# S5 parameter slots widened from four to five, and the Pool engine's chunk preparation loop reordered

A Trainium2 kernel in raw Bass, reviewed for correctness before it was run.

## The reference

~~~python
import math
import jax, jax.numpy as jnp
from jax import lax
import numpy as np
D_MODEL = 2048
BATCH = 1
SEQ = 256
DEPTH = 2
CHUNK = 64
EPS = 1e-6
D_MIX = D_MODEL
D_LRU = D_MIX // 2
LRU_BLOCKS = 16
LRU_BLOCK = D_LRU // LRU_BLOCKS
CONV_WIDTH = 4
LRU_C = 8.0
HEAD_DIM = 64
N_Q_HEADS = (D_MIX - D_LRU) // HEAD_DIM
N_KV_HEADS = 2
Q_PER_KV = N_Q_HEADS // N_KV_HEADS
Q_DIM = N_Q_HEADS * HEAD_DIM
KV_DIM = N_KV_HEADS * HEAD_DIM
IN_COLS = 2 * D_LRU + Q_DIM + 2 * KV_DIM
WINDOW = 128
WINDOW_CHUNKS = WINDOW // CHUNK
S5_GROUP = 16
S5_GROUPS = D_MODEL // S5_GROUP
S5_STATE = 64
D_FF = 4 * D_MODEL
N_EVEN = (DEPTH + 1) // 2
N_ODD = DEPTH // 2
NEG_INF = -1e30
kernel_name = "hybrid_rglru_swa_sink_s5_trunk"
def rmsnorm(x, g):
    xf = x.astype(jnp.float32)
    y = xf * lax.rsqrt(jnp.mean(xf * xf, axis=-1, keepdims=True) + EPS) * g.astype(jnp.float32)
    return y.astype(x.dtype)
def _linear_combine(c1, c2):
    a1, b1 = c1
    a2, b2 = c2
    return a1 * a2, a2 * b1 + b2
def causal_depthwise_conv(x, w, b):
    L = x.shape[1]
    xp = jnp.pad(x, ((0, 0), (CONV_WIDTH - 1, 0), (0, 0)))
    y = b + xp[:, 0:L] * w[0]
    for k in range(1, CONV_WIDTH):
        y = y + xp[:, k:k + L] * w[k]
    return y
def rg_lru(x, w_a, b_a, w_x, b_x, lam):
    B_, L, _ = x.shape
    xf = x.astype(jnp.float32)
    xb = xf.reshape(B_, L, LRU_BLOCKS, LRU_BLOCK)
    r = jax.nn.sigmoid(jnp.einsum('blhi,hij->blhj', xb, w_a.astype(jnp.float32)).reshape(B_, L, D_LRU)
                       + b_a.astype(jnp.float32))
    i = jax.nn.sigmoid(jnp.einsum('blhi,hij->blhj', xb, w_x.astype(jnp.float32)).reshape(B_, L, D_LRU)
                       + b_x.astype(jnp.float32))
    log_a = -LRU_C * r * jax.nn.softplus(-lam.astype(jnp.float32))
    a = jnp.exp(log_a)
    u = jnp.sqrt(-jnp.expm1(2.0 * log_a)) * (i * xf)
    _, h = lax.associative_scan(_linear_combine, (a, u), axis=1)
    return h
def swa_sink_attention(q, k, v, q_gain, k_gain, sinks):
    B_, L = q.shape[:2]
    n_chunks = L // CHUNK
    q = rmsnorm(q.astype(jnp.float32), q_gain)
    k = rmsnorm(k.astype(jnp.float32), k_gain)
    v = v.astype(jnp.float32)
    qc = q.reshape(B_, n_chunks, CHUNK, N_KV_HEADS, Q_PER_KV, HEAD_DIM)
    def band(t):
        t = t.reshape(B_, n_chunks, CHUNK, N_KV_HEADS, HEAD_DIM)
        tp = jnp.pad(t, ((0, 0), (WINDOW_CHUNKS - 1, 0), (0, 0), (0, 0), (0, 0)))
        return jnp.concatenate([tp[:, s:s + n_chunks] for s in range(WINDOW_CHUNKS)], axis=2)
    kb, vb = band(k), band(v)
    chunk_idx = jnp.arange(n_chunks)[:, None]
    key_slot = jnp.arange(WINDOW_CHUNKS * CHUNK)[None, :] // CHUNK
    valid = chunk_idx >= (WINDOW_CHUNKS - 1 - key_slot)
    scores = jnp.einsum('bnqkgd,bnjkd->bnkgqj', qc, kb) * (HEAD_DIM ** -0.5)
    scores = jnp.where(valid[None, :, None, None, None, :], scores, NEG_INF)
    sink = sinks.astype(jnp.float32).reshape(N_KV_HEADS, Q_PER_KV)[None, None, :, :, None, None]
    m = jnp.maximum(jnp.max(scores, axis=-1, keepdims=True), sink)
    p = jnp.exp(scores - m)
    denom = jnp.sum(p, axis=-1, keepdims=True) + jnp.exp(sink - m)
    o = jnp.einsum('bnkgqj,bnjkd->bnqkgd', p / denom, vb)
    return o.reshape(B_, L, Q_DIM)
def s5_grouped(u, lam_re, lam_im, log_step, b_re, b_im, c_re, c_im, d_skip):
    B_, L, _ = u.shape
    uf = u.astype(jnp.float32).reshape(B_, L, S5_GROUPS, S5_GROUP)
    lam = lax.complex(lam_re.astype(jnp.float32), lam_im.astype(jnp.float32))
    step = jnp.exp(log_step.astype(jnp.float32))[:, None]
    lam_bar = jnp.exp(lam * step)
    b = lax.complex(b_re.astype(jnp.float32), b_im.astype(jnp.float32))
    b_bar = ((lam_bar - 1.0) / lam)[:, :, None] * b
    bu = jnp.einsum('blgh,gph->blgp', uf.astype(jnp.complex64), b_bar)
    a = jnp.broadcast_to(lam_bar, bu.shape)
    _, h = lax.associative_scan(_linear_combine, (a, bu), axis=1)
    c = lax.complex(c_re.astype(jnp.float32), c_im.astype(jnp.float32))
    y = jnp.real(jnp.einsum('blgp,ghp->blgh', h, c)) \
        + d_skip.astype(jnp.float32).reshape(S5_GROUPS, S5_GROUP) * uf
    return y.reshape(B_, L, D_MODEL)
def setup_inputs(seed: int = 0) -> dict:
    key = jax.random.key(seed)
    ks = jax.random.split(key, 32)
    f32 = jnp.float32
    nrm = lambda k, shape, s: jax.random.normal(k, shape, f32) * s
    x = jax.random.normal(ks[0], (BATCH, SEQ, D_MODEL), f32)
    mix_norm_e = 1.0 + nrm(ks[1], (N_EVEN, D_MODEL), 0.02)
    w_in_e = nrm(ks[2], (N_EVEN, D_MODEL, IN_COLS), D_MODEL ** -0.5)
    conv_w = nrm(ks[3], (N_EVEN, CONV_WIDTH, D_LRU), CONV_WIDTH ** -0.5)
    conv_b = nrm(ks[4], (N_EVEN, D_LRU), 0.01)
    lru_wa = nrm(ks[5], (N_EVEN, LRU_BLOCKS, LRU_BLOCK, LRU_BLOCK), LRU_BLOCK ** -0.5)
    lru_ba = nrm(ks[6], (N_EVEN, D_LRU), 0.01)
    lru_wx = nrm(ks[7], (N_EVEN, LRU_BLOCKS, LRU_BLOCK, LRU_BLOCK), LRU_BLOCK ** -0.5)
    lru_bx = nrm(ks[8], (N_EVEN, D_LRU), 0.01)
    a_pow = jax.random.uniform(ks[9], (N_EVEN, D_LRU), f32, 0.9, 0.999)
    s = a_pow ** (1.0 / LRU_C)
    lru_lambda = jnp.log(s) - jnp.log1p(-s)
    q_gain = 1.0 + nrm(ks[10], (N_EVEN, HEAD_DIM), 0.02)
    k_gain = 1.0 + nrm(ks[11], (N_EVEN, HEAD_DIM), 0.02)
    sinks = nrm(ks[12], (N_EVEN, N_Q_HEADS), 0.5)
    w_out_e = nrm(ks[13], (N_EVEN, D_MIX, D_MODEL), D_MIX ** -0.5)
    mix_norm_o = 1.0 + nrm(ks[14], (N_ODD, D_MODEL), 0.02)
    n_idx = jnp.broadcast_to(jnp.arange(S5_STATE, dtype=f32), (N_ODD, S5_GROUPS, S5_STATE))
    s5_lam_re = -0.5 + nrm(ks[15], (N_ODD, S5_GROUPS, S5_STATE), 0.01)
    s5_lam_im = jnp.pi * n_idx + nrm(ks[16], (N_ODD, S5_GROUPS, S5_STATE), 0.01)
    s5_log_step = jax.random.uniform(ks[17], (N_ODD, S5_GROUPS), f32, math.log(1e-3), math.log(1e-1))
    s5_b_re = nrm(ks[18], (N_ODD, S5_GROUPS, S5_STATE, S5_GROUP), (2 * S5_GROUP) ** -0.5)
    s5_b_im = nrm(ks[19], (N_ODD, S5_GROUPS, S5_STATE, S5_GROUP), (2 * S5_GROUP) ** -0.5)
    s5_c_re = nrm(ks[20], (N_ODD, S5_GROUPS, S5_GROUP, S5_STATE), 0.5)
    s5_c_im = nrm(ks[21], (N_ODD, S5_GROUPS, S5_GROUP, S5_STATE), 0.5)
    s5_d = nrm(ks[22], (N_ODD, D_MODEL), 1.0)
    w_glu = nrm(ks[23], (N_ODD, D_MODEL, 2 * D_MODEL), D_MODEL ** -0.5)
    ffn_norm = 1.0 + nrm(ks[24], (DEPTH, D_MODEL), 0.02)
    w_up = nrm(ks[25], (DEPTH, D_MODEL, D_FF), D_MODEL ** -0.5)
    w_down = nrm(ks[26], (DEPTH, D_FF, D_MODEL), D_FF ** -0.5)
    return {"x": x, "mix_norm_e": mix_norm_e, "w_in_e": w_in_e, "conv_w": conv_w, "conv_b": conv_b,
            "lru_wa": lru_wa, "lru_ba": lru_ba, "lru_wx": lru_wx, "lru_bx": lru_bx,
            "lru_lambda": lru_lambda, "q_gain": q_gain, "k_gain": k_gain, "sinks": sinks,
            "w_out_e": w_out_e, "mix_norm_o": mix_norm_o, "s5_lam_re": s5_lam_re,
            "s5_lam_im": s5_lam_im, "s5_log_step": s5_log_step, "s5_b_re": s5_b_re,
            "s5_b_im": s5_b_im, "s5_c_re": s5_c_re, "s5_c_im": s5_c_im, "s5_d": s5_d,
            "w_glu": w_glu, "ffn_norm": ffn_norm, "w_up": w_up, "w_down": w_down}
def reference(x, mix_norm_e, w_in_e, conv_w, conv_b, lru_wa, lru_ba, lru_wx, lru_bx, lru_lambda,
              q_gain, k_gain, sinks, w_out_e, mix_norm_o, s5_lam_re, s5_lam_im, s5_log_step,
              s5_b_re, s5_b_im, s5_c_re, s5_c_im, s5_d, w_glu, ffn_norm, w_up, w_down):
    B_, L, _ = x.shape
    split_at = [D_LRU, 2 * D_LRU, 2 * D_LRU + Q_DIM, 2 * D_LRU + Q_DIM + KV_DIM]
    for layer in range(DEPTH):
        j = layer // 2
        if layer % 2 == 0:
            h = rmsnorm(x, mix_norm_e[j])
            proj = h @ w_in_e[j]
            x_br, gate_br, q, k, v = jnp.split(proj, split_at, axis=-1)
            x_br = causal_depthwise_conv(x_br, conv_w[j], conv_b[j])
            y_lru = rg_lru(x_br, lru_wa[j], lru_ba[j], lru_wx[j], lru_bx[j], lru_lambda[j]) \
                * jax.nn.gelu(gate_br.astype(jnp.float32))
            y_att = swa_sink_attention(q.reshape(B_, L, N_Q_HEADS, HEAD_DIM),
                                       k.reshape(B_, L, N_KV_HEADS, HEAD_DIM),
                                       v.reshape(B_, L, N_KV_HEADS, HEAD_DIM),
                                       q_gain[j], k_gain[j], sinks[j])
            mixed = jnp.concatenate([y_lru, y_att], axis=-1).astype(x.dtype)
            x = x + mixed @ w_out_e[j]
        else:
            h = rmsnorm(x, mix_norm_o[j])
            y = s5_grouped(h, s5_lam_re[j], s5_lam_im[j], s5_log_step[j], s5_b_re[j], s5_b_im[j],
                           s5_c_re[j], s5_c_im[j], s5_d[j])
            g = jax.nn.gelu(y).astype(x.dtype) @ w_glu[j]
            val, gate = jnp.split(g, 2, axis=-1)
            x = x + val * jax.nn.sigmoid(gate)
        h = rmsnorm(x, ffn_norm[layer])
        x = x + jnp.square(jax.nn.relu(h @ w_up[layer])) @ w_down[layer]
    return x
_drawn_inputs = setup_inputs
def setup_inputs(seed=0):
    import zlib
    import numpy as np
    out = dict(_drawn_inputs(seed))
    spreads = {}
    factors = {'mix_norm_e': 6.058,
     'conv_b': 8.342,
     'lru_ba': 48.781,
     'lru_bx': 46.082,
     'q_gain': 8.0,
     'k_gain': 8.0,
     'sinks': 8.0,
     'mix_norm_o': 184.435,
     's5_lam_re': 200.0,
     'ffn_norm': 8.0}
    for name, (base, spread) in spreads.items():
        noise = np.random.default_rng([zlib.crc32(name.encode()), seed]).standard_normal(out[name].shape)
        drawn = base * np.exp(spread * noise) if base else spread * noise
        out[name] = __import__('jax').numpy.asarray(drawn.astype(out[name].dtype))
    for name, factor in factors.items():
        out[name] = (out[name] * factor).astype(out[name].dtype)
    return out
~~~

## The kernel before

This version passed the check below.

Parts that the change does not touch are left out, as marked.

~~~python
from contextlib import ExitStack, contextmanager
import math
import concourse.bass as bass
from concourse import mybir
F32 = mybir.dt.float32
F32R = mybir.dt.float32r
ACT = mybir.ActivationFunctionType
ALU = mybir.AluOpType
AX = mybir.AxisListType
P = 128
D = 2048
L = 256
KC = D // P
EPS = 1e-6
DL = D // 2
LC = DL // P
NKV = 2
NH = 2 * LC + NKV
HD = 64
CH = 64
NCH = L // CH
QKV0 = 2 * DL
LRU_C = 8.0
FF = 4 * D
QTR = FF // D
UK = 4
NU = KC // UK
TW = 2 * P
NT = 64
TPC = 4
SH = 16
CT = 4
NC4 = L // CT
NSLOT = 4
S_IN, S_OUT, S_DIR, S_COS, S_SIN, S_ALL = 0, 512, 1024, 1280, 1536, 2048
TWO_PI_INV = 1.0 / (2.0 * math.pi)
MAGIC = 1.5 * 2.0 ** 23
PI_HI = 6.28125
PI_MID = 0.0019350051879882812
PI_LO = 2.0 * math.pi - PI_HI - PI_MID
PI_CLAMP = 3.1415925
P_Q = 0
P_KV = P_Q + 4
P_XB = P_KV + 1
P_GT = P_XB + 4
P_OUT = P_GT + 4
P_MLP0 = P_OUT + 8
P_GLU = P_MLP0 + 16 * QTR
P_MLP1 = P_GLU + 16
SLOT_SUM, SLOT_ROOT, SLOT_INV, SLOT_WIDE, SLOT_Q = 1, 2, 3, 4, 5
ATT0 = 6
GATE0 = ATT0 + 2 * LC
G_MIX0, G_MIX1, G_FF0, G_FF1, C_D, C_CW, C_CB = 0, 16, 32, 48, 64, 80, 112
N_PCOL = 120
C_BA, C_BX, C_LAM, C_QG, C_KG = 0, 8, 16, 24, 25
N_PCOL2 = 26
N_PAR = 20
class Tally:
# ... lines 59 to 61 left out
    def value(self):
        return self.start + self.count
    def skip(self, n):
        self.count += n
# ... lines 66 to 77 left out
    seen = [t.seen for t, _ in per_trip]
    with eng.Fori(0, n) as i:
        for (t, k), at in zip(per_trip, entry):
            t.start, t.count = at + i * k, 0
        yield i
        for (t, k), was in zip(per_trip, seen):
            assert t.seen - was == k, (t.sem, t.seen - was, k)
    for (t, k), at, was in zip(per_trip, entry, seen):
        t.start, t.count, t.seen = at + n * k, 0, was + n * k
def trunk_kernel(nc, x, mix_norm_e, w_in_e, conv_w, conv_b, lru_wa, lru_ba, lru_wx, lru_bx, lru_lambda,
                 q_gain, k_gain, sinks, w_out_e, mix_norm_o, s5_lam_re, s5_lam_im, s5_log_step,
                 s5_b_re, s5_b_im, s5_c_re, s5_c_im, s5_d, w_glu, ffn_norm, w_up, w_down, out):
    w_in, w_out, w_gl = w_in_e[0], w_out_e[0], w_glu[0]
    ctx = ExitStack()
    with ctx:
        def sb(name, shape, dt=F32, on=ctx):
            return on.enter_context(nc.sbuf_tensor(name, shape, dt))
        def sem(name):
            return ctx.enter_context(nc.semaphore(name))
        par_d = nc.dram_tensor("s5_params", (KC, P, S_ALL), F32, kind="Internal").ap()
        u_d = nc.dram_tensor("s5_u", (KC, P, L), F32, kind="Internal").ap()
        y_d = nc.dram_tensor("s5_y_d", (KC, P, L), F32, kind="Internal").ap()
        xT = sb("xT", [P, KC, L])
        with ExitStack() as o:
            slot = sb("slot", [P, NSLOT, S_ALL], on=o)
        A1 = sb("A1", [P, KC, 2 * L], F32R)
        with ExitStack() as o:
            xc = sb("xc", [P, LC, L], on=o)
            lr = sb("lr", [P, LC, L], on=o)
            s5w = sb("s5w", [P, 20, NT], on=o)
            prow = sb("prow", [N_PCOL, P], on=o)
            prow2 = sb("prow2", [N_PCOL2, P], on=o)
            lrow = sb("lrow", [P, P], on=o)
            srow = sb("srow", [1, 2 * NT + 2 * LC], on=o)
        A2 = sb("A2", [P, KC, 2 * L], F32R)
        raw = sb("raw", [P, NU, UK, TW])
        Wh = sb("Wh", [P, NU, UK, TW], F32R)
        Wl = sb("Wl", [P, NU, UK, TW], F32R)
        with ExitStack() as o:
            xin = sb("xin", [P, 2, D], on=o)
        with ExitStack() as o:
            bc = sb("bc", [P, 2, 2, KC * HD], on=o)
            lamp = sb("lamp", [P, 2, NT, CT], on=o)
            ep = sb("ep", [P, 2, NT, CT], on=o)
            t4 = sb("t4", [P, 4, TPC, SH, CT], on=o)
            bp = sb("bp", [P, 2, 2, TPC, SH, CT], on=o)
            ct = sb("ct", [P, 2, 2, TPC, SH], on=o)
            stg = sb("stg", [P, 2, S_ALL], on=o)
            kx = sb("kx", [P, KC, TPC * SH], on=o)
            kd1 = sb("kd1", [P, 2, TPC, SH], on=o)
        with ExitStack() as o:
            us = sb("us", [P, KC, TPC, NC4], on=o)
            us2 = sb("us2", [P, 4, TPC, NC4], on=o)
            ab = sb("ab", [P, 2, 2, TPC, 2, NC4], on=o)
            zb = sb("zb", [P, 2, TPC, 2, NC4], on=o)
            pp = sb("pp", [P, 2, 2, TPC, 2, NC4 + 1], on=o)
            yb = sb("yb", [P, 2, TPC, NC4], on=o)
            yt = sb("yt", [P, 3, L], on=o)
            uc = sb("uc", [P, 2, 2, CT, NC4], on=o)
            rss = sb("rss", [P, NC4], on=o)
        with ExitStack() as o:
            lt = sb("lt", [P, LC, L], on=o)
        qT = sb("qT", [P, LC, L])
        kvT = sb("kvT", [P, 2, L])
        with ExitStack() as o:
            li = sb("li", [P, LC, L], on=o)
        xb = sb("xb", [P, LC, L + 3])
        gT = sb("gT", [P, LC, L])
        wax = sb("wax", [P, 2, LC, P])
        with ExitStack() as o:
            la = sb("la", [P, LC, L], on=o)
        pb = sb("pb", [P, 2, NCH, P])
        pt = sb("pt", [P, 2, NCH, P])
        kd = sb("kd", [P, NKV, L])
        vw = sb("vw", [P, 3, P])
        rsel = sb("rsel", [NH, NH, HD])
        cross = sb("cross", [P, 2, 2, L])
        sq = sb("sq", [P, 2, L])
        ss = sb("ss", [P, 2, L])
        rs = sb("rs", [P, L])
        nv = sb("nv", [P, L])
        nw = sb("nw", [P, L])
        xsq = sb("xsq", [P, 2])
        ident = sb("ident", [P, P])
        ones = sb("ones", [P, P])
        hsel = sb("hsel", [P, 34])
        pcol = sb("pcol", [P, N_PCOL])
        pcol2 = sb("pcol2", [P, N_PCOL2])
        lcol = sb("lcol", [P, 2, NT])
        scol = sb("scol", [P, NT + LC])
        rot1 = sb("rot1", [P, 2, NT])
        rot4 = sb("rot4", [P, 2, NT])
        rho = sb("rho", [P, NT])
        rho4 = sb("rho4", [P, NT])
        lam = sb("lam", [P, 2, NT])
        coef = sb("coef", [P, 2, NT])
        dcol = sb("dcol", [P, NT])
        idm = sb("idm", [P, SH])
        jm = sb("jm", [P, CT])
        ls = sb("ls", [P, 6, LC])
        am = sb("am", [P, 2, 6, NCH])
        ps = ctx.enter_context(nc.psum_tensor("ps", [P, 4, 512], F32))
        px = ctx.enter_context(nc.psum_tensor("px", [P, 4, 512], F32))
        x_loaded = [sem(f"x_loaded{i}") for i in range(4)]
        gain_loaded = sem("gain_loaded")
        x_copied = sem("x_copied")
        x_squares = sem("x_squares")
        gain_t = sem("gain_t")
# ... lines 186 to 190 left out
        bc_loaded = sem("bc_loaded")
        slot_loaded = [sem(f"slot_loaded{s}") for s in range(NSLOT)]
        stg_stored = [sem(f"stg_stored{s}") for s in range(2)]
        kd_stored = sem("kd_stored")
# ... lines 195 to 280 left out
        braw = bc[:, 0].rearrange("p k (j h) -> p k j h", h=SH)
        craw = bc[:, 1].rearrange("p k (c n) -> p k c n", c=KC)
        kshift = bc.rearrange("p w k (c n) -> p (w k) c n", c=KC)
        kdir = stg.rearrange("p b (c n) -> p (b c) n", n=TPC * HD)
        identg = ident.rearrange("p (t g h) -> p g t h", t=TPC, g=2)
        def steps_of(c):
            return slice(TPC * c, TPC * c + TPC)
        def win_bank():
            return px[:, 0, :]
        def ct_bank():
            return px[:, 2, 0:2 * HD].rearrange("p (k n) -> p k n", k=2)
        def k_bank():
            return px[:, 1, 0:HD].rearrange("p (t h) -> p t h", t=TPC)
        def v_bank():
            return px[:, 0, :].rearrange("p (t k n) -> p t k n", t=TPC, k=2)
        def y_bank():
            return px[:, 2, 0:L].rearrange("p (t n) -> p t n", t=TPC)
        def rho_bank():
            return px[:, 1, :].rearrange("p (t k n) -> p t k n", t=TPC, k=2)
        def g_bank():
            return px[:, 3, :].rearrange("p (t k n) -> p t k n", t=TPC, k=2)
        def glu_unit(u):
            s, h = divmod(u, 2)
            return s, (P_GLU + h) % 2
        def cos_of(c):
            return slot[:, c % NSLOT, S_COS:S_SIN].rearrange("p (t n) -> p t n", t=TPC).unsqueeze(2)\
                .to_broadcast([P, TPC, 2, NC4])
        def sin_of(c):
            return slot[:, c % NSLOT, S_SIN:S_ALL].rearrange("p (t k n) -> p t k n", t=TPC, k=2)
        root18 = pb[0:NH, 0].rearrange("p n q -> p (n q)")[:, 0:L]
        def squares_of(j, c):
            return pt[:, j % 2].rearrange("p n q -> p (n q)")[:, c * L:c * L + L]
        def wide_root(half):
            return px[:, half // 2, (half % 2) * L:(half % 2) * L + L]
        def out_before(j):
            return {6: range(5), 7: range(5, 6), 8: range(6, 8)}[j]
        def sum_bank(n):
            return px[:, 0 if n == 3 else 3, 0:L]
        def prepared_at(c):
            return 4 + 41 * c // 15
        def gain(col):
            return pcol[:, bass.ds(col, 1)]
        def double_pairs(eng, n_pairs, body, *per_pair, first=0, last=0):
            for j in range(first):
                body(j, j % 2)
            mid = (n_pairs - first - last) // 2
            if mid:
                with trips(eng, mid, *per_pair) as i:
                    body(i * 2 + first, 0)
                    body(i * 2 + (first + 1), 1)
            for j in range(n_pairs - last, n_pairs):
                body(j, j % 2)
        @block.sync
        def _(sp):
# ... lines 335 to 363 left out
            for u in range(NU, 2 * NU):
                load_first(u)
            load_pair(P_Q + 2, w_in, 0, 2 * TW + QKV0)
            sp.wait_ge(zeroed, 1)
            for k, w in enumerate((lru_wa, lru_wx)):
                for h in range(2):
                    half = slice(64 * h, 64 * h + 64)
                    sp.dma_start(wax[half, k, :, half],
                                  w[0].rearrange("(c h) i j -> h i c j", h=2)[h]).then_inc(wax_loaded, 16)
                load_pair(P_Q + 3 + k, w_in, 0, (3 + k) * TW + QKV0)
            with sp.Fori(0, 8) as j:
                load_pair(j + P_XB, w_in, 0, j * TW)
            for j in range(8):
                load_pair(P_OUT + j, w_out, 0, j * TW, turn=2)
            load_mlp(P_MLP0, 0, QTR - 1)
            g = P_MLP0 + 16 * (QTR - 1)
            with sp.Fori(0, 8) as j:
                load_pair(j + g, w_up[0], 0, j * TW + (QTR - 1) * D)
            for j in range(2):
                load_pair(g + 8 + j, w_down[0], (QTR - 1) * D, j * TW)
            sp.wait_ge(unit_done, (g + 8) * NU)
            def load_slot(c):
                if c >= NSLOT:
                    sp.wait_ge(s5_y, c - NSLOT + 1)
                sp.dma_start(slot[:, c % NSLOT, :], par_d[c]).then_inc(slot_loaded[c % NSLOT], 16)
            sp.wait_ge(kd_stored, 16)
            for j in range(2, 8):
                load_pair(g + 8 + j, w_down[0], (QTR - 1) * D, j * TW)
                if j - 2 < NSLOT:
                    load_slot(j - 2)
            def load_glu(u):
                s, h = divmod(u, 2)
                sp.wait_ge(lo_split, P_GLU * NU + u - NU + 1)
                src = w_gl[s * UK * P:(s + 1) * UK * P, h * D:h * D + TW]
                sp.dma_start(raw[:, u % NU], src.rearrange("(c p) n -> p c n", p=P)).then_inc(landed[u % NU], 16)
            def load_third(s):
                sp.wait_ge(lo_split, (P_GLU + 1) * NU + s + 1)
                src = w_gl[s * UK * P:(s + 1) * UK * P, TW:2 * TW]
                sp.dma_start(raw[:, s], src.rearrange("(c p) n -> p c n", p=P)).then_inc(landed[s], 16)
            for u in range(2 * NU):
                load_glu(u)
            for c in range(KC):
                sp.wait_ge(s5_ge, c + 1)
                sp.dma_start(y_d[c].rearrange("(t q) (j n) -> (q j) t n", t=TPC, j=CT), yb[:, c % 2])\
                    .then_inc(y_stored[c % 2], 16)
                if c + NSLOT < KC:
                    load_slot(c + NSLOT)
                sp.wait_ge(y_stored[c % 2], 16 * (c // 2 + 1))
                if c >= 3:
# ... lines 413 to 430 left out
        def _(pe):
            mm = nc.tensor.matmul
            pe.wait_ge(consts, 1)
            pe.wait_ge(gain_loaded, 16)
# ... lines 435 to 445 left out
            def first_unit(u):
# ... lines 447 to 449 left out
                for t in range(2):
                    for c in range(UK):
                        k = s * UK + c
                        cols = slice(t * P, t * P + P)
                        wide = lambda: mm(ps[:, 2 * h + t, :], Wh[:, u % NU, c, cols], A1[:, k, :],
                                          start=(k == 0), stop=(k == KC - 1))
                        half = lambda: mm(ps[:, 2 * h + t, 0:L], Wl[:, u % NU, c, cols], A1[:, k, 0:L],
                                          start=False, stop=False)
                        if k == KC - 1:
                            half()
                            last = wide()
                        else:
                            wide()
                            last = half()
                last.then_inc(unit_done, 1)
            def pair(g, d, A, ready=None, base=0, per_unit=0, turn=0, beside=None):
# ... lines 466 to 468 left out
                for s in range(NU):
# ... lines 470 to 472 left out
                    for t in range(2):
                        for c in range(UK):
                            n = s * UK + c
                            k = (n + turn * UK) % KC
                            cols = slice(t * P, t * P + P)
                            wide = lambda: mm(ps[:, b + t, :], Wh[:, s, c, cols], A[:, k, :],
                                              start=(n == 0), stop=(n == KC - 1))
                            half = lambda: mm(ps[:, b + t, 0:L], Wl[:, s, c, cols], A[:, k, 0:L],
                                              start=False, stop=False)
                            if n == KC - 1:
                                half()
                                last = wide()
                            else:
                                wide()
                                last = half()
# ... lines 488 to 490 left out
            def channel_sum(n):
                pe.wait_ge(squared, 8 * n)
                mm(sum_bank(n), ones[:, :], ss[:, 0], start=True, stop=False)
                mm(sum_bank(n), ones[:, :], ss[:, 1], start=False, stop=True).then_inc(rms_sum, 1)
            def phase(g0, n, A, **ready):
                def body(j, d):
                    pair(j + g0, (g0 + d) % 2, A, **ready)
                double_pairs(pe, n, body)
            def parameters():
# ... lines 500 to 507 left out
                for g in range(2):
                    mm(row[64 * g:64 * g + 64, 274:274 + NT], ones[0:1, 0:64], steps[:, g], start=True, stop=True)
                    last = mm(row[64 * g:64 * g + 64, 274 + NT:274 + NT + LC], ones[0:1, 0:64], snk[:, g],
                              start=True, stop=True)
                last.then_inc(par_t, 1)
# ... lines 513 to 528 left out
            for a in range(2):
                last = mm(sum_bank(1)[:, bass.ts(a, P)], ones[:, :], sq[:, a, 0:P], start=True, stop=True)
            last.then_inc(rms_sum, 1)
            def head_sums(j):
# ... lines 533 to 552 left out
            def scores(i):
# ... lines 554 to 558 left out
                for n in range(NCH):
                    for h in range(2):
                        half = slice(64 * h, 64 * h + 64)
                        k0 = max(n - 1, 0) * CH
                        nk = P if n else CH
                        last = mm(px[half, i % 2, n * P:n * P + nk], qT[half, i, n * CH:n * CH + CH],
                                  kd[half, i // 4, k0:k0 + nk], start=True, stop=True)
                last.then_inc(scored, 1)
            def transpose_probs(i):
# ... lines 568 to 570 left out
                for n in range(NCH):
                    nk = P if n else CH
                    last = nc.tensor.transpose(px[0:nk, 2, n * P:n * P + P], pb[:, i % 2, n, 0:nk], ident[:, :])
                last.then_inc(p_t, 1)
            def weigh_values(i):
# ... lines 576 to 578 left out
                for n in range(NCH):
                    for h in range(2):
                        nk = P if n else CH
                        last = mm(px[64 * h:64 * h + 64, 3, n * CH:n * CH + CH],
                                  vw[0:nk, max(n - 1, 0), 64 * (i // 4):64 * (i // 4) + 64],
                                  pt[0:nk, i % 2, n, 64 * h:64 * h + 64], start=True, stop=True)
                last.then_inc(att_o, 1)
            def gates(c):
# ... lines 587 to 592 left out
                for k in range(2):
                    last = mm(px[:, c % 2, k * L:k * L + L], wax[:, k, c, :], xc[:, c, :], start=True, stop=True)
                last.then_inc(gates_mm, 1)
            def beside(n):
# ... lines 597 to 623 left out
            def s5_c_columns(c):
# ... lines 625 to 628 left out
                for k in range(2):
                    for g in range(2):
                        last = mm(ct_bank()[64 * g:64 * g + 64, k, :], craw[:, k, c, :], identg[:, g], start=True, stop=True)
                last.then_inc(ct_mm, 1)
            def s5_b_rows(c):
# ... lines 634 to 636 left out
                for t in range(TPC):
                    for k in range(2):
                        for g in range(2):
                            own = slice(64 * g, 64 * g + 64)
                            n = (2 * t + k) * HD
                            last = mm(win_bank()[own, n:n + HD], bp[own, c % 2, k, t].rearrange("p h j -> p (h j)"),
                                      ident[own, own], start=True, stop=True)
                last.then_inc(win_mm, 1)
            def s5_kernels(c):
# ... lines 646 to 648 left out
                for t in range(TPC):
                    for k in range(2):
                        for g in range(2):
                            own = slice(64 * g, 64 * g + 64)
                            last = mm(k_bank()[own, t, :], bp[own, c % 2, k, t].rearrange("p h j -> p (h j)"),
                                      ct[own, c % 2, k, t, :], start=(k == 0), stop=(k == 1))
                last.then_inc(k_mm, 1)
            def prepare(n):
# ... lines 657 to 662 left out
            def mlp(g0, a1_at, a1_unit, a2_at, norm, last_hook=None, hook=None):
# ... lines 664 to 669 left out
                if hook:
                    for q in range(QTR - 1):
# ... lines 672 to 674 left out
                        for j in range(8):
                            down(j, j % 2, q)
                            hook(q * 16 + 8 + j)
                else:
                    double_pairs(pe, 8, up, first=2)
                    double_pairs(pe, 8, down)
                    with pe.Fori(1, QTR - 1) as q:
                        double_pairs(pe, 8, lambda j, d: up(j, d, q, False))
                        double_pairs(pe, 8, lambda j, d: down(j, d, q))
                double_pairs(pe, 8, lambda j, d: up(j, d, QTR - 1, False))
                def last_down(j, d):
                    if last_hook and isinstance(j, int):
                        last_hook(j)
                    down(j, d, QTR - 1)
                double_pairs(pe, 8, last_down, last=2 if last_hook else 0)
            mlp(P_MLP0, 8, 2, 16, 2, hook=prepare)
            def s5_in(c):
                pe.wait_ge(us_ready, c + 1)
                pe.wait_ge(slot_loaded[c % NSLOT], 16 * (c // NSLOT + 1))
                if c >= 1:
                    pe.wait_ge(s5_rot, c)
                for t in range(TPC):
                    for k in range(2):
                        for g in range(2):
                            own = slice(64 * g, 64 * g + 64)
                            n = S_IN + (2 * t + k) * HD
                            last = mm(v_bank()[own, t, k, :], slot[own, c % NSLOT, n:n + HD], us2[own, c % 4, t, :],
                                      start=True, stop=True)
                last.then_inc(s5_v, 1)
            def s5_out(c):
                pe.wait_ge(s5_p, c + 1)
                if c >= 1:
                    pe.wait_ge(s5_ge, c)
                direct = slot[:, c % NSLOT, S_DIR:S_COS].rearrange("p (t n) -> p t n", t=TPC)
                for t in range(TPC):
                    for g in range(2):
                        own = slice(64 * g, 64 * g + 64)
                        mm(y_bank()[own, t, :], direct[own, t], us2[own, c % 4, t, :], start=True, stop=False)
                    for k, w, m in ((0, 0, 0), (0, 1, 1), (1, 1, 0), (1, 0, 1)):
                        for g in range(2):
                            own = slice(64 * g, 64 * g + 64)
                            n = S_OUT + (2 * t + k) * HD
                            last = mm(y_bank()[own, t, :], slot[own, c % NSLOT, n:n + HD], pp[own, c % 2, w, t, m, 0:NC4],
                                      start=False, stop=((k, m) == (1, 1)))
                last.then_inc(s5_y, 1)
            channel_sum(3)
            pe.wait_ge(rms_var, 3)
            def glu_piece(n):
                u, t = divmod(n, 2)
                s, d = glu_unit(u)
                if n == 0:
                    pe.wait_ge(pair_read, P_GLU)
                if t == 0:
                    pe.wait_ge(lo_split, P_GLU * NU + u + 1)
                    pe.wait_ge(a2_ready, 48 + UK * (s + 1))
                for c in range(UK):
                    k = s * UK + c
                    cols = slice(t * P, t * P + P)
                    wide = lambda: mm(ps[:, 2 * d + t, :], Wh[:, u % NU, c, cols], A2[:, k, :],
                                      start=(k == 0), stop=(k == KC - 1))
                    half = lambda: mm(ps[:, 2 * d + t, 0:L], Wl[:, u % NU, c, cols], A2[:, k, 0:L],
                                      start=False, stop=False)
                    if k == KC - 1:
                        half()
                        last = wide()
                    else:
                        wide()
                        last = half()
# ... lines 743 to 772 left out
        def _(act):
# ... lines 774 to 844 left out
            def softmax_exp(i):
# ... lines 846 to 849 left out
                for n in range(NCH):
                    nk = P if n else CH
                    fn(pb[:, d, n, 0:nk], px[:, d, n * P:n * P + nk], ACT.Exp, bias=am[:, d, 1, n:n + 1],
                       scale=HD ** -0.5, accum_out=am[:, d, 2, n:n + 1])
                fn(am[:, d, 3, :], am[:, d, 1, :], ACT.Exp, bias=scol[:, NT + i:NT + i + 1]).then_inc(expd, 1)
            def copy_probs(i):
# ... lines 856 to 991 left out
            def s5_gelu(c):
                act.wait_ge(s5_y, c + 1)
                if c >= 2:
                    act.wait_ge(y_stored[c % 2], 16 * (c // 2))
                fn(yb[:, c % 2], y_bank(), ACT.Gelu_apprx_tanh).then_inc(s5_ge, 1)
            def s5_high(c):
                act.wait_ge(y_loaded[c % 3], 16 * (c // 3 + 1))
# ... lines 999 to 1042 left out
        def _(dve):
# ... lines 1044 to 1125 left out
            W = [s5w[:, k, :] for k in range(20)]
# ... lines 1127 to 1130 left out
            S = [ls[:, k, :] for k in range(6)]
# ... lines 1132 to 1264 left out
            def beside(n):
# ... lines 1266 to 1269 left out
                if n == SLOT_SUM:
                    dve.wait_ge(qk_sum, 5)
                    ts(nv[0:NH, :], px[0:NH, 3, L:2 * L], 1.0 / HD, EPS, ALU.mult, ALU.add).then_inc(qk_var, 1)
                    dve.wait_ge(v_t, 1)
                    nc.vector.tensor_copy(vw[:, :, :], px[:, 2, 0:3 * P].rearrange("p (w n) -> p w n", w=3))\
# ... lines 1275 to 1312 left out
            for g in range(P_XB, P_OUT):
                j = g - P_XB
                dest = xb[:, 2 * j:2 * j + 2, 3:3 + L] if j < 4 else gT[:, 2 * j - 8:2 * j - 6, :]
                pair(g, g % 2, beside=lambda s: beside(j * NU + s))
                tt(dest, cross[:, g % 2], rs2, ALU.mult).then_inc(xb_ready if j < 4 else g_ready, 1)
            for c in range(0, LC, 4):
                h = slice(c, c + 4)
# ... lines 1320 to 1382 left out
            def s5_rotate(c):
# ... lines 1384 to 1386 left out
                tt(ab[:, c % 2, 0], v_bank(), cos_of(c), ALU.mult)
                tt(ab[:, c % 2, 1], v_bank(), sin_of(c), ALU.mult).then_inc(s5_rot, 1)
            def s5_scan(c):
                dve.wait_ge(s5_z, c + 1)
# ... lines 1391 to 1398 left out
                tt(pp[:, c % 2, 0, :, :, 1:NC4 + 1], g_bank(), cos_of(c), ALU.mult)
                tt(pp[:, c % 2, 1, :, :, 1:NC4 + 1], g_bank(), sin_of(c), ALU.mult).then_inc(s5_p, 1)
            s5_rotate(0)
            dve.wait_ge(pp_zero, 1)
# ... lines 1403 to 1432 left out
        def _(pool):
# ... lines 1434 to 1461 left out
            for col, src in ((C_QG, q_gain), (C_KG, k_gain)):
                for h in range(2):
                    pool.dma_start(prow2[col:col + 1, h * HD:h * HD + HD], src).then_inc(par_loaded, 16)
            pool.dma_start(lrow[0:NT, :], s5_lam_re[0].rearrange("(j g) p -> j (g p)", g=2)).then_inc(par_loaded, 16)
            pool.dma_start(lrow[NT:P, :], s5_lam_im[0].rearrange("(j g) p -> j (g p)", g=2)).then_inc(par_loaded, 16)
            pool.dma_start(srow[0:1, 0:2 * NT], s5_log_step).then_inc(par_loaded, 16)
            pool.dma_start(srow[0:1, 2 * NT:], sinks).then_inc(par_loaded, 16)
            nc.gpsimd.memset(wax[:, :, :, :], 0.0).then_inc(zeroed, 1)
            nc.gpsimd.tensor_copy(rsel[:, :, :], ident[0:NH, 0:NH].unsqueeze(2).to_broadcast([NH, NH, HD]))\
                .then_inc(zeroed, 1)
            def zero_squares():
# ... lines 1473 to 1482 left out
            for j in range(4):
                c = slice(2 * j, 2 * j + 2)
                pool.wait_ge(xb_ready, j + 1)
                def column(k):
                    return pcol[:, k + 2 * j:k + 2 * j + 2].unsqueeze(2).to_broadcast([P, 2, L])
                link(tt(xc[:, c], xb[:, c, 0:L], column(C_CW), ALU.mult))
                for k in range(1, 4):
# ... lines 1490 to 1507 left out
            pool.dma_start(dcol[CT - 1::CT, :], s5_d[0].rearrange("(t q) -> q t", q=2 * SH), allow_slow_non_contiguous=True)\
                .then_inc(d_loaded, 16)
            nc.gpsimd.memset(stg[:, :, S_DIR:S_COS], 0.0).then_inc(d_zero, 1)
            norm_squares(2, 0)
            def product(out_re, out_im, a, b):
# ... lines 1513 to 1519 left out
            def power(i):
                return [lamp[:, k, :, i - 1] for k in range(2)]
            def weight(j):
                return [ep[:, k, :, j] for k in range(2)]
            pool.wait_ge(s5_small, 1)
            for k in range(2):
# ... lines 1526 to 1533 left out
            pool.wait_ge(d_loaded, 16)
            def b_powers(c):
                if c >= 2:
                    pool.wait_ge(win_mm, c - 1)
                    pool.wait_ge(k_mm, c - 1)
                braws = [braw[:, k, steps_of(c)].unsqueeze(3).to_broadcast([P, TPC, SH, CT]) for k in range(2)]
                weights = [ep[:, k, steps_of(c)].unsqueeze(2).to_broadcast([P, TPC, SH, CT]) for k in range(2)]
                link(tt(t4[:, 0], braws[0], weights[0], ALU.mult))
                link(tt(t4[:, 1], braws[1], weights[1], ALU.mult))
# ... lines 1543 to 1546 left out
                if c >= 2:
                    pool.wait_ge(kx_ready, c - 1)
                tt(kd1[:, c % 2], idm[:, :].unsqueeze(1).to_broadcast([P, TPC, SH]),
                   dcol[:, steps_of(c)].unsqueeze(2).to_broadcast([P, TPC, SH]), ALU.mult).then_inc(kd1_ready, 1)
            def turns(c):
                if c >= 2:
                    pool.wait_ge(stg_stored[c % 2], 16 * (c // 2))
                cos = stg[:, c % 2, S_COS:S_SIN].rearrange("p (t n) -> p t n", t=TPC)
                sin = stg[:, c % 2, S_SIN:S_ALL].rearrange("p (t k n) -> p t k n", t=TPC, k=2)
                half = t4.rearrange("p w t h j -> p w (t h j)")
                tmp = [half[:, w, 0:TPC * NC4 // 2].rearrange("p (t n) -> p t n", t=TPC) for w in range(4)]
                tt_copy = nc.gpsimd.tensor_copy
                tt_copy(cos[:, :, 0], rot4[:, 0, steps_of(c)])
                link(tt_copy(sin[:, :, 0, 0], rot4[:, 1, steps_of(c)]))
                n = 1
                while n < NC4:
                    c0, s0 = cos[:, :, 0:n], sin[:, :, 0, 0:n]
                    ct_, st_ = [v[:, :, n - 1:n].to_broadcast([P, TPC, n]) for v in (cos, sin[:, :, 0])]
                    link(tt(tmp[0][:, :, 0:n], c0, ct_, ALU.mult))
                    link(tt(tmp[1][:, :, 0:n], s0, st_, ALU.mult))
                    link(tt(tmp[2][:, :, 0:n], s0, ct_, ALU.mult))
                    link(tt(tmp[3][:, :, 0:n], c0, st_, ALU.mult))
                    tt(cos[:, :, n:2 * n], tmp[0][:, :, 0:n], tmp[1][:, :, 0:n], ALU.subtract)
                    link(tt(sin[:, :, 0, n:2 * n], tmp[2][:, :, 0:n], tmp[3][:, :, 0:n], ALU.add))
                    n *= 2
                link(nc.gpsimd.tensor_scalar(sin[:, :, 1], sin[:, :, 0], -1.0, None, ALU.mult))
            def c_powers(c):
                pool.wait_ge(ct_ready, c + 1)
                cs = [ct[:, c % 2, k].unsqueeze(3).to_broadcast([P, TPC, SH, CT]) for k in range(2)]
                ls_ = [lamp[:, k, steps_of(c)].unsqueeze(2).to_broadcast([P, TPC, SH, CT]) for k in range(2)]
                to = stg[:, c % 2, S_OUT:S_DIR].rearrange("p (t k h i) -> p t k h i", t=TPC, k=2, i=CT)
                link(tt(t4[:, 0], cs[0], ls_[0], ALU.mult))
                link(tt(t4[:, 1], cs[1], ls_[1], ALU.mult))
                link(tt(t4[:, 2], cs[1], ls_[0], ALU.mult))
                link(tt(t4[:, 3], cs[0], ls_[1], ALU.mult))
                tt(to[:, :, 0], t4[:, 0], t4[:, 1], ALU.add)
                tt(to[:, :, 1], t4[:, 2], t4[:, 3], ALU.subtract).then_inc(wout_ready, 1)
            def store(c):
                pool.wait_ge(win_ready, c + 1)
                pool.wait_ge(wout_ready, c + 1)
                pool.dma_start(par_d[c], stg[:, c % 2, :]).then_inc(stg_stored[c % 2], 16)
            for c in range(KC):
                b_powers(c)
                turns(c)
                c_powers(c)
                store(c)
            pool.wait_ge(ct_mm, KC)
            nc.gpsimd.memset(kshift, 0.0).then_inc(d_zero, 1)
            pool.wait_ge(d_zero, 3)
            pool.wait_ge(kx_ready, KC)
            for i in range(CT):
                for j in range(i + 1):
                    pool.dma_start(kshift[j::CT, i], kx[CT - 1 - i + j::CT]).then_inc(kd_shifted, 16)
            for b in range(2):
                pool.wait_ge(stg_stored[b], 16 * (KC // 2))
            pool.wait_ge(kd_shifted, 16 * 10)
            for i in range(CT):
                last = nc.gpsimd.tensor_copy(kdir.rearrange("p c (n i) -> p i c n", i=CT)[:, i], kshift[:, i])
            link(last)
            pool.dma_start(par_d[:, :, S_DIR:S_COS].rearrange("c p n -> p c n"), kdir).then_inc(kd_stored, 16)
            pool.wait_ge(kd_stored, 16)
            nc.gpsimd.memset(pp[:, :, :, :, :, 0:1], 0.0).then_inc(pp_zero, 1)
            def input_rows(i):
                b = i % 2
                pool.wait_ge(u_stored[b], 16 * (i // 2 + 1))
                if i >= 2:
                    pool.wait_ge(u_loaded[b], 16 * (i // 2))
                pool.dma_start(us[:, 2 * i:2 * i + 2].rearrange("p c t n -> p (c t) n"),
                               u_d[2 * i:2 * i + 2].rearrange("c (t q) (j n) -> (q j) (c t) n", t=TPC, j=CT))\
# ... lines 1616 to 1625 left out
            def s5_input(c):
# ... lines 1627 to 1629 left out
                pool.wait_ge(u_loaded[i % 2], 16 * (i // 2 + 1))
                tt(us2[:, c % 4], us[:, c], rss[:, :].unsqueeze(1).to_broadcast([P, TPC, NC4]), ALU.mult).then_inc(us_ready, 1)
            def s5_turned(c):
                pool.wait_ge(s5_rot, c + 1)
# ... lines 1634 to 1651 left out
_INS = ["x", "mix_norm_e", "w_in_e", "conv_w", "conv_b", "lru_wa", "lru_ba", "lru_wx", "lru_bx", "lru_lambda",
        "q_gain", "k_gain", "sinks", "w_out_e", "mix_norm_o", "s5_lam_re", "s5_lam_im", "s5_log_step",
        "s5_b_re", "s5_b_im", "s5_c_re", "s5_c_im", "s5_d", "w_glu", "ffn_norm", "w_up", "w_down"]
_OUTS = [((1, L, D), "float32")]
def kernel(**inputs):
# ... lines 1657 to 1662 left out
    for name in _INS:
        a = _np.ascontiguousarray(inputs[name])
        arrays[f"in_{name}_dram"] = a
        args.append(nc.dram_tensor(f"in_{name}_dram", a.shape, _mybir.dt.from_np(a.dtype), kind="ExternalInput").ap())
    for i, (shape, dtype) in enumerate(_OUTS):
        dt = _mybir.dt.from_np(_np.dtype(dtype))
        args.append(nc.dram_tensor(f"out_{i}_dram", shape, dt, kind="ExternalOutput").ap())
    trunk_kernel(nc, *args)
    r = _run(nc, [arrays], core_ids=[0])
    got = tuple(r.results[0][f"out_{i}_dram"] for i in range(len(_OUTS)))
    return got[0]
~~~

## The change

The S5 layer streams its per-chunk parameters from `par_d` through a ring of SBUF slots. The change adds a fifth slot in its own tensor, `slot_last`, because the first four exactly fill the space shared with `A1`, so loads run one chunk further ahead of the PE. On the Pool engine, `b_powers(c + 1)` is issued before `c_powers(c)`. The PE's inputs for the next chunk are then ready earlier, and Pool does useful work while `ct_ready` is pending.

~~~diff
--- before.py
+++ after.py
@@ -30,9 +30,9 @@
 TPC = 4
 SH = 16
 CT = 4
 NC4 = L // CT
-NSLOT = 4
+NSLOT = 5
 S_IN, S_OUT, S_DIR, S_COS, S_SIN, S_ALL = 0, 512, 1024, 1280, 1536, 2048
 TWO_PI_INV = 1.0 / (2.0 * math.pi)
 MAGIC = 1.5 * 2.0 ** 23
 PI_HI = 6.28125
@@ -98,9 +98,9 @@
         u_d = nc.dram_tensor("s5_u", (KC, P, L), F32, kind="Internal").ap()
         y_d = nc.dram_tensor("s5_y_d", (KC, P, L), F32, kind="Internal").ap()
         xT = sb("xT", [P, KC, L])
         with ExitStack() as o:
-            slot = sb("slot", [P, NSLOT, S_ALL], on=o)
+            slot = sb("slot", [P, NSLOT - 1, S_ALL], on=o)
         A1 = sb("A1", [P, KC, 2 * L], F32R)
         with ExitStack() as o:
             xc = sb("xc", [P, LC, L], on=o)
             lr = sb("lr", [P, LC, L], on=o)
@@ -157,8 +157,9 @@
         rs = sb("rs", [P, L])
         nv = sb("nv", [P, L])
         nw = sb("nw", [P, L])
         xsq = sb("xsq", [P, 2])
+        slot_last = sb("slot_last", [P, S_ALL])
         ident = sb("ident", [P, P])
         ones = sb("ones", [P, P])
         hsel = sb("hsel", [P, 34])
         pcol = sb("pcol", [P, N_PCOL])
@@ -301,13 +302,15 @@
             return px[:, 3, :].rearrange("p (t k n) -> p t k n", t=TPC, k=2)
         def glu_unit(u):
             s, h = divmod(u, 2)
             return s, (P_GLU + h) % 2
+        def slot_of(c):
+            return slot[:, c % NSLOT, :] if c % NSLOT < NSLOT - 1 else slot_last[:, :]
         def cos_of(c):
-            return slot[:, c % NSLOT, S_COS:S_SIN].rearrange("p (t n) -> p t n", t=TPC).unsqueeze(2)\
+            return slot_of(c)[:, S_COS:S_SIN].rearrange("p (t n) -> p t n", t=TPC).unsqueeze(2)\
                 .to_broadcast([P, TPC, 2, NC4])
         def sin_of(c):
-            return slot[:, c % NSLOT, S_SIN:S_ALL].rearrange("p (t k n) -> p t k n", t=TPC, k=2)
+            return slot_of(c)[:, S_SIN:S_ALL].rearrange("p (t k n) -> p t k n", t=TPC, k=2)
         root18 = pb[0:NH, 0].rearrange("p n q -> p (n q)")[:, 0:L]
         def squares_of(j, c):
             return pt[:, j % 2].rearrange("p n q -> p (n q)")[:, c * L:c * L + L]
         def wide_root(half):
@@ -384,9 +387,9 @@
             sp.wait_ge(unit_done, (g + 8) * NU)
             def load_slot(c):
                 if c >= NSLOT:
                     sp.wait_ge(s5_y, c - NSLOT + 1)
-                sp.dma_start(slot[:, c % NSLOT, :], par_d[c]).then_inc(slot_loaded[c % NSLOT], 16)
+                sp.dma_start(slot_of(c), par_d[c]).then_inc(slot_loaded[c % NSLOT], 16)
             sp.wait_ge(kd_stored, 16)
             for j in range(2, 8):
                 load_pair(g + 8 + j, w_down[0], (QTR - 1) * D, j * TW)
                 if j - 2 < NSLOT:
@@ -697,25 +700,25 @@
                     for k in range(2):
                         for g in range(2):
                             own = slice(64 * g, 64 * g + 64)
                             n = S_IN + (2 * t + k) * HD
-                            last = mm(v_bank()[own, t, k, :], slot[own, c % NSLOT, n:n + HD], us2[own, c % 4, t, :],
+                            last = mm(v_bank()[own, t, k, :], slot_of(c)[own, n:n + HD], us2[own, c % 4, t, :],
                                       start=True, stop=True)
                 last.then_inc(s5_v, 1)
             def s5_out(c):
                 pe.wait_ge(s5_p, c + 1)
                 if c >= 1:
                     pe.wait_ge(s5_ge, c)
-                direct = slot[:, c % NSLOT, S_DIR:S_COS].rearrange("p (t n) -> p t n", t=TPC)
+                direct = slot_of(c)[:, S_DIR:S_COS].rearrange("p (t n) -> p t n", t=TPC)
                 for t in range(TPC):
                     for g in range(2):
                         own = slice(64 * g, 64 * g + 64)
                         mm(y_bank()[own, t, :], direct[own, t], us2[own, c % 4, t, :], start=True, stop=False)
                     for k, w, m in ((0, 0, 0), (0, 1, 1), (1, 1, 0), (1, 0, 1)):
                         for g in range(2):
                             own = slice(64 * g, 64 * g + 64)
                             n = S_OUT + (2 * t + k) * HD
-                            last = mm(y_bank()[own, t, :], slot[own, c % NSLOT, n:n + HD], pp[own, c % 2, w, t, m, 0:NC4],
+                            last = mm(y_bank()[own, t, :], slot_of(c)[own, n:n + HD], pp[own, c % 2, w, t, m, 0:NC4],
                                       start=False, stop=((k, m) == (1, 1)))
                 last.then_inc(s5_y, 1)
             channel_sum(3)
             pe.wait_ge(rms_var, 3)
@@ -1584,11 +1587,13 @@
             def store(c):
                 pool.wait_ge(win_ready, c + 1)
                 pool.wait_ge(wout_ready, c + 1)
                 pool.dma_start(par_d[c], stg[:, c % 2, :]).then_inc(stg_stored[c % 2], 16)
+            b_powers(0)
             for c in range(KC):
-                b_powers(c)
                 turns(c)
+                if c + 1 < KC:
+                    b_powers(c + 1)
                 c_powers(c)
                 store(c)
             pool.wait_ge(ct_mm, KC)
             nc.gpsimd.memset(kshift, 0.0).then_inc(d_zero, 1)
~~~

## The check

The check is the build for the chip, then a run in the instruction-level simulator with its race detector on. The run must end, and the outputs must be finite and agree with the reference within bounds. The ways it can end:

A. it passes
B. a data race: two accesses to the same memory (SBUF, PSUM or DRAM) that nothing orders, a PSUM bank conflict among them
C. a semaphore race: a wait that different increments can meet, or an increment or clear that is not ordered with a wait and can change what the wait sees
D. deadlock or hang: instructions wait on each other for ever, whether the build finds the cycle, the simulator stops, or the run times out
E. NaN or inf turns up in an output or on the way
F. wrong values: finite, but they differ from the reference by more than the check allows
G. a read of memory that was never written or still holds another tile's data, or an access out of bounds
H. the build refuses the kernel: no space, an operand or instruction that the hardware rules do not allow, or a check of the builder such as low-precision accumulation
I. the chip stops the program with an error

## The review, before the run

**Pool scratch `t4`.** `b_powers`, `turns` (as `tmp`) and `c_powers` all write it, and all run on Pool.
- Before, the order was `b_powers(c)`, `turns(c)`, `c_powers(c)`, `store(c)`. The first `link` in `turns` came between the reads that close `b_powers` and the next write of `t4`. `store` waits on `wout_ready`, which closed the reads of `c_powers`.
- Now `turns(c)` ends in a `link`, so the writes of `b_powers(c + 1)` are covered.
- `c_powers(c)` follows `b_powers(c + 1)` directly. Only `pool.wait_ge(ct_ready, c + 1)` stands between them, and it does not imply that `b_powers(c + 1)` has finished.
- The last operations of `b_powers`, presumably two into `bp`, read `t4`. The next instruction but one or two rewrites `t4[:, 0]`.
- This is a write after a read on one in-order engine, on the same partitions. Each Q7 core serves its own 16 partitions in order, so the values are safe. The skill's GPSIMD page warns about reads of partitions that another core wrote, and that is not the case here.
- The open question is whether the race detector wants a semaphore for this. The `link` calls shown serve reads after writes.

**`ct[c % 2]`.** Pool reads it in `c_powers(c)` and the PE reads it in `s5_kernels(c)`; the writer for chunk c+2 is hidden.
- In the old order a finished `b_powers(c + 1)` implied a finished `c_powers(c)`. It no longer does.
- The writer therefore needs its own wait on `wout_ready`. That this is a named semaphore rather than a `link` suggests another engine waits on it, but the line is not shown.

**`bp` and `kd1`.** Both are double-buffered. `b_powers(c + 1)` still waits for `win_mm`, `k_mm` and `kx_ready` to reach c, that is, chunks 0 to c-1. That covers the reuse of half `(c + 1) % 2`.

**Deadlock on Pool.** Those waits concern chunk c-1. That chunk needs `b_powers(c - 1)`, its `ct`, and at most `store(c - 3)` for its `stg` half. All were issued earlier, and nothing of chunk c-1 should need `c_powers(c)` or `store(c)`. `b_powers(1)` has no such wait, and the guard `c + 1 < KC` gives exactly 16 calls.

**`stg`.** `turns(c)` keeps its `stg_stored` wait. The writer of the S_IN part already needed its own wait, because the old `b_powers(c)` also preceded `turns(c)`. Safe.

**Slot ring.**
- `slot_of(c)` uses indices 0 to 3 of `slot` and sends residue 4 to `slot_last`. `cos_of`, `sin_of`, `load_slot`, `s5_in` and `s5_out` all use it, so no visible index reaches 4 in the four-slot tensor.
- First loads: `for j in range(2, 8)` has six trips, so chunks 0 to 4 are loaded, after `kd_stored`.
- Later loads: `load_slot(c + 5)` for c = 0 to 10 covers chunks 5 to 15. It waits for `s5_y` to reach c+1, which follows the PE's and DVE's last reads of chunk c.
- The PE waits for `16 * (c // NSLOT + 1)`. Slot 0 holds chunks 0, 5, 10 and 15 and reaches 64; the others hold three chunks and reach 48. A second load on one semaphore starts only after the PE has met the first, so no increments mix.
- DVE reads follow through `s5_v`.

**Space.**
- `slot` stays at 32768 bytes per partition and still coincides with `A1`.
- `slot_last` sits after `xsq`, past the overlaid groups, whose longest ends near byte 181760. It therefore aliases nothing live.
- The total rises from about 199464 to about 207656 bytes. The skill's SBUF page leaves about 208 KiB (212992), so it fits with some 5 KiB to spare.
- One more semaphore is needed, which should be harmless.

**Shapes, values and uninitialised reads.** `slot_of(c)` is `[P, 2048]`, the same shape as `par_d[c]`. Each S_* slice has the same bounds as before. Every slot is fully loaded before it is read, and the arithmetic is unchanged.

**Least trusted place.** The unlinked reuse of `t4` from `b_powers(c + 1)` into `c_powers(c)`, followed by the hidden `ct` writer.

Chances: A 57%, B 31%, C 1%, D 4%, E 1%, F 2%, G 1%, H 3%, I 0%.

Forecast: A

## The result

The version failed with a data race.

~~~text
RaceCondition: Single-core race (core 0)
WRITE(t4) without proper synchronization with prior op READ(t4) which is Pool instruction #181, but this WRITE is only synchronized with Pool instructions through #180.
Prior Instruction I-15218 :  PL TensorTensor wait:S[pool_seq]>=123 out=[dt.float32@bp_set+512:[[1024, 128], [1, 256]]] in=[dt.float32@t4_set:[[1024, 128], [1, 256]], dt.float32@t4_set+256:[[1024, 128], [1, 256]]] op=AluOpType.subtract 
Current Instruction I-15222 :  PL TensorTensor wait:S[ct_ready]>=1 out=[dt.float32@t4_set:[[1024, 128], [1, 256]]] in=[dt.float32@ct_set:[[256, 128], [1, 64], [0, 4]], dt.float32@lamp_set:[[512, 128], [4, 4], [0, 16], [1, 4]]] op=AluOpType.mult  update:S[pool_seq]++1
~~~

## The repair

A later version passed the same check. Against the failing version:

~~~diff
--- before.py
+++ after.py
@@ -1569,18 +1569,19 @@
                     link(tt(tmp[1][:, :, 0:n], s0, st_, ALU.mult))
                     link(tt(tmp[2][:, :, 0:n], s0, ct_, ALU.mult))
                     link(tt(tmp[3][:, :, 0:n], c0, st_, ALU.mult))
                     tt(cos[:, :, n:2 * n], tmp[0][:, :, 0:n], tmp[1][:, :, 0:n], ALU.subtract)
                     link(tt(sin[:, :, 0, n:2 * n], tmp[2][:, :, 0:n], tmp[3][:, :, 0:n], ALU.add))
                     n *= 2
                 link(nc.gpsimd.tensor_scalar(sin[:, :, 1], sin[:, :, 0], -1.0, None, ALU.mult))
             def c_powers(c):
                 pool.wait_ge(ct_ready, c + 1)
+                pool.wait_ge(bp_ready, min(c + 2, KC))
                 cs = [ct[:, c % 2, k].unsqueeze(3).to_broadcast([P, TPC, SH, CT]) for k in range(2)]
                 ls_ = [lamp[:, k, steps_of(c)].unsqueeze(2).to_broadcast([P, TPC, SH, CT]) for k in range(2)]
                 to = stg[:, c % 2, S_OUT:S_DIR].rearrange("p (t k h i) -> p t k h i", t=TPC, k=2, i=CT)
                 link(tt(t4[:, 0], cs[0], ls_[0], ALU.mult))
                 link(tt(t4[:, 1], cs[1], ls_[1], ALU.mult))
                 link(tt(t4[:, 2], cs[1], ls_[0], ALU.mult))
                 link(tt(t4[:, 3], cs[0], ls_[1], ALU.mult))
                 tt(to[:, :, 0], t4[:, 0], t4[:, 1], ALU.add)
                 tt(to[:, :, 1], t4[:, 2], t4[:, 3], ALU.subtract).then_inc(wout_ready, 1)
~~~

## Why

**The fault.** Two Pool helpers share the scratch `t4`, and the change placed them back to back, with no wait on Pool between the last read and the next write that covers that read.

In the new loop the order is `turns(c)`, `b_powers(c + 1)`, `c_powers(c)`, `store(c)`. `b_powers` combines products held in `t4` into `bp` and then writes `kd1`. `c_powers(c)` then opens with `pool.wait_ge(ct_ready, c + 1)` and `link(tt(t4[:, 0], cs[0], ls_[0], ALU.mult))`.

**Matching the message to the code.**
- The current instruction waits for `S[ct_ready]>=1`, which is `c + 1` for c = 0. It multiplies `ct_set` by `lamp_set` into `t4_set` at offset 0. It is the first product of `c_powers(0)`.
- The prior instruction subtracts `t4_set` and `t4_set+256` into `bp_set+512`. One half of `bp` per partition is 2·4·16·4 = 512 elements, so this is `bp[:, 1, 0]`, the odd half. Before `c_powers(0)` only `b_powers(1)` writes that half.
- The subtract carries `wait:S[pool_seq]>=123`, the last wait on Pool's own progress before it. The tool says Pool is synchronised through #180, and the subtract is #181.
- `ct_ready`, whose increment is left out, appears to say that the columns of chunk 0 are in `ct`. By the tool's count it does not cover the subtract of `b_powers(1)`. `kd1_ready`, raised by the `kd1` product in between, is not waited for on Pool there.

So the write of `t4[:, 0]` is ordered with nothing later than #180, and the detector reports it.

**Why the old order passed.** `b_powers(c)` was followed by `turns(c)`, whose `link(tt_copy(sin[:, :, 0, 0], ...))` comes before the first write to `tmp`, the view of `t4`. `turns(c)` ends in a `link` before `c_powers(c)`. After `c_powers(c)`, `store(c)` waits for `wout_ready`, which its last reading instruction raises. These waits have uses of their own, and they also closed the write-after-reads on `t4` among these three helpers. The reorder removed one such wait from between a reader and the next writer.

**The repair.** Its one line is `pool.wait_ge(bp_ready, min(c + 2, KC))` in `c_powers`. When `c_powers(c)` runs, `b_powers` has been called c + 2 times, or 16 times at c = 15, where the guard `c + 1 < KC` skips the call. If `bp_ready` rises once per call, on the last write to `bp`, the wait holds Pool until the reads of `t4` are complete. That line is left out, but the counts fit and the version passed. On that reading the wait puts a real completion order between reader and writer, so it cures the missing order and does not hide it from the checker.

Nothing else differs between the failing and passing versions. The fifth slot, `slot_last`, `slot_of` and the reordered loop all stay. They therefore pass once this order exists, as does the reuse of `ct`.

**Not settled.** The message shows one conflict. Whether later writes in `c_powers(0)`, or later trips, would also have been reported was not run. Whether the failing version's values would have been right was not shown either.

## On a chip

Probably only the checker objects. The Trainium skill's page "GPSIMD Engine Reference" says that each Q7 core serves its own 16 partitions and starts the next instruction once its share of the last is finished, and both instructions use the same partitions of `t4`. No chip run is shown, and the page's measured hazard is a different one: reading partitions that another core wrote.

## The review in hindsight

The review found the exact place, called it least trusted, and still chose A with B at 31%. It wrote "Each Q7 core serves its own 16 partitions in order, so the values are safe" and left open "whether the race detector wants a semaphore for this". The first statement answers a question about the chip's values. The check asks whether anything orders the two accesses.

The printed code leaned towards B. In `c_powers` the products into `t4` are each wrapped in `link` before `tt(to[:, :, 0], t4[:, 0], t4[:, 1], ALU.add)`, on the same engine and the same partitions. By the in-order argument those links would be needless too. Their presence suggests that program order on Pool does not count as order here. The review set them aside as serving "reads after writes", with nothing to show that the detector treats the other direction more leniently.

It was right on the slot ring, the space and the freedom from deadlock, as the repaired version shows by passing with those parts unchanged.

## What to carry to other kernels

When two helpers that share scratch are reordered on one engine, list each last read and next write in the new order and name the wait or explicit drain between them that shows the read complete; a wait on something else, such as `ct_ready` here, does not count. A wait put there for another purpose may have been the only thing ordering the reuse. In this check, program order on the Pool engine did not order a write after a read, even on the same partitions. An argument that the hardware would keep the values right does not answer a race detector.
